# A change to a kernel

A Trainium2 kernel in raw Bass. Each change is traced through the code before it is run; then its result is given, and at the end why.

## The inputs

From the reference program:

~~~python
D_MODEL = 2048
BATCH = 1
SEQ = 256
DEPTH = 1
N_META = 16
CONV_W = D_MODEL // 2
N_CONV_GROUPS = 16
CONV_K = 3
RWKV_W = D_MODEL // 2
HEAD_N = 64
N_RWKV_HEADS = RWKV_W // HEAD_N
DECAY_LORA = 96
AAA_LORA = 96
GATE_LORA = 256
D_FF = 5632
FFN_K = 3
RMS_EPS = 1e-6
GN_EPS = 64e-5
DECAY_SCALE = math.exp(-0.5)
CONV_COLS = 3 * CONV_W
RWKV_COLS = 3 * RWKV_W + DECAY_LORA + AAA_LORA + GATE_LORA
IN_COLS = CONV_COLS + RWKV_COLS
N_MIXERS = 4
HEAD_DIM = 64
N_HEADS = D_MODEL // HEAD_DIM
N_KV_HEADS = N_HEADS // 4
GQA_GROUP = N_HEADS // N_KV_HEADS
WINDOW = 128
Q_BLOCK = 128
DIFF_HEADS = D_MODEL // (2 * HEAD_DIM)
DIFF_V_DIM = 2 * HEAD_DIM
HGRN_HEAD_DIM = 128
HGRN_HEADS = D_MODEL // HGRN_HEAD_DIM
HGRN_CHUNK = 64
IDX_HEADS = 16
IDX_DIM = 64
TOPK_MAX = 256
CONV_WIDTH = 3
NUM_BUCKETS = 32
MAX_DISTANCE = 128
N_SWA = len(range(0, DEPTH, N_MIXERS))
N_DIFF = len(range(1, DEPTH, N_MIXERS))
N_HGRN = len(range(2, DEPTH, N_MIXERS))
SWA_IN = sum(SWA_SPLITS)
def setup_inputs(seed=0):
    out = dict(first_inputs(seed))
    for name, value in second_inputs(seed + 1).items():
        if name != "x":
            out[name + "_2"] = value
    return out
def setup_inputs(seed=0):
    import zlib
    import numpy as np
    out = dict(_drawn_inputs(seed))
    spreads = {}
    factors = {'w_decay_up': 8.0, 'k_k': 7.489, 'ln_x_b': 3.223, 'swa_sinks_2': 5.346}
    for name, (base, spread) in spreads.items():
        noise = np.random.default_rng([zlib.crc32(name.encode()), seed]).standard_normal(out[name].shape)
        drawn = base * np.exp(spread * noise) if base else spread * noise
        out[name] = __import__('jax').numpy.asarray(drawn.astype(out[name].dtype))
    for name, factor in factors.items():
        out[name] = (out[name] * factor).astype(out[name].dtype)
    return out
~~~

## The kernel

This version passes the check below. Parts that the changes do not touch are left out, as marked.

~~~python
import math
from contextlib import ExitStack
import numpy as np
import concourse.bass as bass
from concourse import mybir
F32 = mybir.dt.float32
F32R = mybir.dt.float32r
ALU = mybir.AluOpType
ACT = mybir.ActivationFunctionType
P = 128
D = 2048
KT = D // P
SEQ = 256
N_META = 16
L = SEQ + N_META
# ... lines 16 to 18 left out
RT = RW // P
HEAD = 64
# ... lines 21 to 49 left out
C = 64
CHUNK_LENGTHS = [64, 64, 64, 64, 16]
LEVELS = [6, 6, 6, 6, 4]
SLOTS_OF = [["gram", "turn"] + [part + str(l) for l in range(1, LEVELS[c]) for part in "PJ"] + ["update", "output"]
            for c in range(len(CHUNK_LENGTHS))]
SLOTS_OF[-1] += ["center", "var"]
SLOT = {}
for _c, _names in enumerate(SLOTS_OF):
    for _name in _names:
        SLOT[_c, _name] = len(SLOT)
HALVES = {"gram": 2, "turn": 2, "P1": 1, "J1": 2, "P2": 1, "J2": 2, "P3": 1, "J3": 2, "P4": 1, "J4": 2, "P5": 1,
# ... lines 61 to 67 stand in the diff
for (_c, _name), _s in SLOT.items():
    _k = HALVES_OF[_c].get(_name, 0)
    FILL[_s] = range(_n, _n + _k)
# ... lines 71 to 81 left out
for _ab in WEAVE:
    _parts = []
    for _k in _ab:
        _parts.append(range(_n, _n + _k))
# ... lines 86 to 92 left out
    def add(self):
        self.n = self.n + 1
        return self.n
# ... lines 96 to 100 left out
def program(nc, d):
    with ExitStack() as ctx:
        def sem(name):
            return ctx.enter_context(nc.semaphore(name))
# ... lines 105 to 121 left out
        bones = persistent("bones", [P, P])
        rstd = persistent("rstd", [P, L])
        rstd_post = persistent("rstd_post", [P, L])
        LENT = base[0] - 4 * L
# ... lines 126 to 147 left out
        bk = region("bk", [P, RT, 2, C], 120352)
        lmask = region("lmask", [P, 6, C], 124448)
        gmask = region("gmask", [P, 2, C], 125984)
        identc = region("identc", [P, C], 126496)
        pend = region("pend", [P, len(CHUNK_LENGTHS), RT], 126752)
        center = region("center", [P, P], 126912)
        b_ = region("b", [P, RT, L], 0)
        kn = region("kn", [P, RT, L], 8704)
# ... lines 156 to 170 left out
        ga, gak, grb, grk = chunk_buffer("ga"), chunk_buffer("gak"), chunk_buffer("grb"), chunk_buffer("grk")
        am = [chunk_buffer("am0"), chunk_buffer("am1")]
        ub, vb, bt, kt = chunk_buffer("ub"), chunk_buffer("vb"), chunk_buffer("bt"), chunk_buffer("kt")
# ... lines 174 to 178 left out
        tt = at("tt", [P, RT, C], F32, LENT)
        tn = at("tn", [P, RT, C], F32, LENT + 4 * RT * C)
        qb = at("qb", [P, RT, C], F32, LENT + 8 * RT * C)
        zb = at("zb", [P, RT, C], F32, LENT + 12 * RT * C)
        st = region("st", [P, RT, C], 52224)
# ... lines 184 to 187 left out
        ysq = [region("ysq", [P, RT, C], 95200)] * 3 + [kt, bt]
# ... lines 189 to 218 left out
        ps = ctx.enter_context(nc.psum_tensor("ps", [P, 8, 512], F32))
# ... lines 220 to 236 left out
        dve_step, z_edge_zero = sem("dve_step"), sem("z_edge_zero")
        yv_ready, y_high, y_low = sem("yv_ready"), sem("y_high"), sem("y_low")
        z_ready = sem("z_ready")
# ... lines 240 to 245 stand in the diff
        kt_ready, vb_ready, bt_ready, tn_ready, tt_ready = (sem("kt_ready"), sem("vb_ready"), sem("bt_ready"),
                                                            sem("tn_ready"), sem("tt_ready"))
        am_ready, q_done, q_ready, dn_done, dt_done = (sem("am_ready"), sem("q_done"), sem("q_ready"), sem("dn_done"),
                                                       sem("dt_done"))
        z_done, zb_ready, u_done, u_ready, s_done, st_ready, y_done, y_ready = (
            sem("z_done"), sem("zb_ready"), sem("u_done"), sem("u_ready"), sem("s_done"), sem("st_ready"),
            sem("y_done"), sem("y_ready"))
        keys_ready, bonus_keys_ready, bonus_done, bonus_ready = (sem("keys_ready"), sem("bonus_keys_ready"),
                                                                 sem("bonus_done"), sem("bonus_ready"))
        centered, ysq_ready, spread_done, yroot_ready = (sem("centered"), sem("ysq_ready"), sem("spread_done"),
                                                         sem("yroot_ready"))
# ... lines 257 to 271 left out
        def over(ap, tiles):
            return ap.unsqueeze(1).broadcast_to([ap.shape[0], tiles, ap.shape[1]])
# ... lines 274 to 292 left out
        root_column, inverse_column = root[:, 0:3], root[:, 4:7]
        XSPLIT = {"w_in": 0, "gate_up": 1, "in2": 2, "up2": 3}
        PAIRS = D_FF // 512
# ... lines 296 to 301 stand in the diff
            return sum(LEVELS[:c]) + l + 1
        def inner(c, l):
            return sum(LEVELS[:c]) - c + l
        def turned_level(c, l):
            return sum(LEVELS[:c]) - c + l + 1
        def not_last(c, l):
            return sum(LEVELS[:c]) - 2 * c + l
        def bank(b):
            return ps[:, b, :].rearrange("p (f t) -> p f t", f=RT)
        def grams(b):
            return ps[:, b:b + 2, :].rearrange("p b (f x t) -> p (b f) x t", f=4, x=2)
        HEAD_ROWS = [slice(0, HEAD), slice(HEAD, P)]
        block = ctx.enter_context(nc.Block())
        @block.sync
        def _(sp):
            def tiles_in(j):
                sp.dma_start(h[:, 2 * j:2 * j + 2, :], d["ht"][:, 2 * j:2 * j + 2, :]).then_inc(h_landed[j], 16)
            constants = [(ones, "ones", consts), (table, "table", consts), (onehot, "onehot", consts),
                         (maskrow, "maskrow", consts), (ident, "ident", consts), (bones, "bones", consts),
# ... lines 321 to 357 left out
        def _(pool):
# ... lines 359 to 365 left out
            for s, (name, n) in enumerate(SUMS):
                q0 = SQ0[name]
                def add(k, slot):
                    pool.wait_ge(sq_ready, q0 + k + 1)
                    pool.wait_ge(sq_added, q0 + k)
                    pool.tensor_tensor(sq_sum[:, 0:n], sq_sum[:, 0:n], sq[:, slot, 0:n], ALU.add).then_inc(sq_added, 1)
# ... lines 372 to 391 left out
                for c, m in enumerate(CHUNK_LENGTHS):
                    t0 = T0[c]
                    pool.wait_ge(exp_ready, 2 * c + 2)
# ... lines 395 to 400 stand in the diff
                    pool.tensor_tensor(bk[:, :, 0, 0:m], b_[:, :, t0:t0 + m], pinv[:, :, 0:m], ALU.mult).then_inc(bk_ready, 1)
                    pool.wait_ge(bk_ready, 2 * c + 1)
                    pool.tensor_tensor(bk[:, :, 1, 0:m], z[:, 4:12, 1 + t0:1 + t0 + m], pinv[:, :, 0:m],
# ... lines 404 to 406 left out
        def _(act):
            def high(n, slot):
# ... lines 409 to 415 left out
                act.activation(wh[:, slot], raw[:, slot], ACT.Copy).then_inc(high_ready, 1)
# ... lines 417 to 427 left out
            def take_root(name):
                act.wait_ge(ss_done, SUM[name] + 1)
                if name in OUTPUTS:
# ... lines 431 to 437 left out
                    act.activation(rstd_post[:, 0:n], ps[:, 2, 0:n], ACT.Copy).then_inc(rstd_ready, 1)
# ... lines 439 to 442 left out
            def x_tile(name, k, t0, gain):
                n = TOKENS[name]
                act.activation(x_halves(name)[0][:, k, 0:n], h[:, k, t0:t0 + n], ACT.Copy, scale=vcol(gain, k)).then_inc(x_high, 1)
# ... lines 446 to 493 left out
            def plain(name, evacuate, skipped=0, stops={}, ahead=0, late=0):
                first, per = FIRST[name], CHUNKS[name]
                for g in range(skipped, GROUPS[name]):
# ... lines 497 to 505 left out
                    head = min(count, 1)
# ... lines 507 to 561 left out
            act.activation(rkr[:], kn[:], ACT.Square).then_inc(pre_act, 1)
# ... lines 563 to 568 left out
            def decays(c):
                n, t0 = CHUNK_LENGTHS[c], T0[c]
                if c:
                    act.wait_ge(fac_ready, c)
                    act.wait_ge(bk_ready, 2 * c)
                act.activation(pe1[:, :, 1:n + 1], cum[:, :, t0:t0 + n], ACT.Exp, scale=-DECAY_SCALE).then_inc(exp_ready, 1)
                act.activation(pinv[:, :, 0:n], cum[:, :, t0:t0 + n], ACT.Exp, scale=DECAY_SCALE).then_inc(exp_ready, 1)
# ... lines 576 to 579 left out
            def refill(s):
                g = ENDED.get(s - 2)
                if g in (9, 12):
                    half = (g - 9) // 3
                    act.wait_ge(yv_ready, half + 1)
                    act.activation(ych[:, TILE_HALF[half]], bg[:], ACT.Copy).then_inc(y_high, 1)
                for n in USED[s]:
                    high(n + RING, n % RING)
            def squares_of_y(c):
                n, t0, b = CHUNK_LENGTHS[c], T0[c], bank(7)
                act.wait_ge(centered, c + 1)
                act.activation(ysq[c][:, :, 0:n], b[:, :, 0:n], ACT.Square)
                act.activation(kn[:, :, t0:t0 + n], b[:, :, 0:n], ACT.Copy).then_inc(ysq_ready, 1)
            def spread_of_y(c):
                n = CHUNK_LENGTHS[c]
                act.wait_ge(spread_done, c + 1)
                act.activation(ysq[c][:, :, 0:n], bank(7)[:, :, 0:n], ACT.Sqrt, scale=1.0 / HEAD,
                               bias=gn_eps[:, 0:1]).then_inc(yroot_ready, 1)
            def gates(half):
                act.wait_ge(pre_pe, 7 + half)
                act.wait_ge(bk_ready, 2 * N_RC)
                act.activation(gate[:, TILE_HALF[half]], ps[:, 0:4, 0:LG], ACT.Copy)
                for f in range(4 * half, 4 * half + 4):
                    last = act.activation(gatew[:, f], ps[:, f % 4, 0:LG], ACT.Copy, scale=vcol("ln_w", f))
# ... lines 604 to 613 stand in the diff
                    act.wait_ge(b_turned, c + 1)
                    act.activation(bt[:], bank(5), ACT.Copy).then_inc(bt_ready, 1)
                refill(SLOT[c, "turn"])
# ... lines 617 to 634 stand in the diff
                refill(SLOT[c, "update"])
                act.wait_ge(y_done, c + 1)
                act.activation(kn[:, :, t0:t0 + n], bank(4)[:, :, 0:n], ACT.Copy).then_inc(y_ready, 1)
                refill(SLOT[c, "output"])
                if c == LAST - 1:
# ... lines 640 to 642 left out
            act.activation(yrh[:, :, 0:TA - TG], yg[:, :, 0:TA - TG], ACT.Copy).then_inc(y_high, 1)
            squares_of_y(LAST)
            refill(SLOT[LAST, "center"])
            spread_of_y(LAST)
            refill(SLOT[LAST, "var"])
            act.wait_ge(yg_ready, 2)
            act.activation(yrh[:, :, TA - TG:LG], yg[:, :, TA - TG:LG], ACT.Copy).then_inc(y_high, 1)
# ... lines 650 to 655 left out
            def feed_forward(name, block2):
# ... lines 657 to 663 left out
                def activated(p):
                    act.wait_ge(av_ready, p + P0 + 1)
                    act.activation(acth[:, bass.ds(p * 4, 4), :], av[:], ACT.Copy).then_inc(act_high, 1)
                def low_halves(p, half):
# ... lines 668 to 670 left out
                    act.activation(ups[half][:], ps[:, 4 * half:4 * half + 4, SEQ:2 * SEQ], ACT.Copy).then_inc(ups_ready, 1)
# ... lines 672 to 749 left out
        def _(dve):
            steps = Count()
# ... lines 752 to 754 left out
            def lows(first, count, slot=0):
                for c in range(count):
                    low(first + c, (slot + c) % RING)
# ... lines 758 to 801 left out
            def plain(name, evacuate, skipped=0, stops={}, middles={}, ahead=0, late=0):
                first, per = FIRST[name], CHUNKS[name]
                for g in range(skipped, GROUPS[name]):
# ... lines 805 to 812 left out
                    head = min(count, 1)
# ... lines 814 to 886 left out
            def inverse_lengths(c, half):
                n, t0 = CHUNK_LENGTHS[c], T0[c]
                part = rkr[:, TILE_HALF[half], t0:t0 + n]
                dve.wait_ge(pre_act, 9)
                dve.tensor_scalar(part, part, 1e-12, None, ALU.max).then_inc(dve_step, 1)
                dve.wait_ge(dve_step, steps.add())
                dve.reciprocal(part, part).then_inc(dve_step, 1)
                steps.add()
            def unit_keys(c):
                n, t0 = CHUNK_LENGTHS[c], T0[c]
                dve.wait_ge(dve_step, steps.n)
                dve.scalar_tensor_tensor(kn[:, :, t0:t0 + n], kn[:, :, t0:t0 + n], -1.0, rkr[:, :, t0:t0 + n], ALU.mult,
                                         ALU.mult).then_inc(dve_step, 1)
                dve.wait_ge(dve_step, steps.add())
# ... lines 901 to 945 left out
            lows(49, 3, 1)
            z_read(5)
            lows(52, 1)
# ... lines 949 to 955 stand in the diff
                g = ENDED.get(s - 1)
                if g is None:
                    return
                half, part = divmod(g - 7, 3)
                dve.wait_ge(chunk_used, 8 * (g + 1))
                if part == 2:
# ... lines 962 to 964 left out
                    dve.tensor_tensor(bg[:], ps[:, 0:4, 2:LG + 2], over(rstd[:, TG:L], 4), ALU.mult).then_inc(group_read, 1)
                else:
                    if half:
                        dve.wait_ge(taps_done, half)
                    dve.tensor_tensor((hg if part else cg)[:], ps[:, 0:4, 0:LG + 2], over(rstd[:, TG - 2:L], 4),
                                      ALU.mult).then_inc(group_read, 1)
            def conv_rest(s):
                for age in range(4):
# ... lines 973 to 975 left out
                    half, part = divmod(g - 7, 3)
                    if part == 1 and age == 0:
                        dve.wait_ge(group_read, g + 1)
                        dve.tensor_tensor(cg[:], cg[:], hg[:], ALU.mult).then_inc(dve_step, 1)
                        conv_step[0] = steps.add()
                    elif part == 1 and age == 1:
                        dve.wait_ge(dve_step, conv_step[0])
                        for j in range(4):
                            last = dve.tensor_scalar(cc[:, j], cg[:, j, 0:LG], vcol("conv_w", 4 * half + j), None, ALU.mult)
                        last.then_inc(dve_step, 1)
                        conv_step[0] = steps.add()
                    elif part == 1:
                        tap = age - 1
                        dve.wait_ge(dve_step, conv_step[0])
# ... lines 990 to 995 left out
                        else:
                            last.then_inc(dve_step, 1)
                            conv_step[0] = steps.add()
                    elif part == 2 and age == 0:
# ... lines 1000 to 1002 left out
                    elif part == 2 and age == 2:
# ... lines 1004 to 1010 left out
                for n in USED.get(s - 1, []):
                    low(n + RING, n % RING)
# ... lines 1013 to 1018 stand in the diff
                zr = z[:, 12:20, now]
                r_k = vec[:, VEC["r_k"]:VEC["r_k"] + RT].unsqueeze(2).broadcast_to([P, RT, CHUNK_LENGTHS[c]])
                dve.tensor_tensor(zr, zr, r_k, ALU.mult).then_inc(dve_step, 1)
                dve.wait_ge(dve_step, steps.add())
                dve.tensor_tensor(zr, zr, z[:, 4:12, now], ALU.mult).then_inc(bonus_keys_ready, 1)
            def bonuses(c, b):
                n, now = CHUNK_LENGTHS[c], slice(1 + T0[c], 1 + T0[c] + CHUNK_LENGTHS[c])
                dve.wait_ge(bonus_done, c + 1)
                dve.tensor_tensor(z[:, 20:28, now], z[:, 20:28, now], bank(b)[:, :, 0:n], ALU.mult).then_inc(bonus_ready, 1)
            def inverse_spread(c, half):
                part = ysq[c][:, TILE_HALF[half], 0:CHUNK_LENGTHS[c]]
                dve.wait_ge(yroot_ready, c + 1)
                dve.reciprocal(part, part).then_inc(dve_step, 1)
                steps.add()
            def unit_y(c):
                n, t0 = CHUNK_LENGTHS[c], T0[c]
                dve.wait_ge(dve_step, steps.n)
                dve.tensor_tensor(kn[:, :, t0:t0 + n], kn[:, :, t0:t0 + n], ysq[c][:, :, 0:n], ALU.mult).then_inc(yn_ready, 1)
            def gated_bonus(t0, t1, landed_bonuses):
                dve.wait_ge(pre_act, 11)
                dve.wait_ge(bonus_ready, landed_bonuses)
# ... lines 1040 to 1042 left out
                last.then_inc(dve_step, 1)
                steps.add()
            def gated(t0, t1, units):
                out = yg[:, :, t0 - TG:t1 - TG]
                dve.wait_ge(yn_ready, units)
                dve.tensor_tensor(out, kn[:, :, t0:t1], gatew[:, :, t0 - TG:t1 - TG], ALU.mult).then_inc(dve_step, 1)
                dve.wait_ge(dve_step, steps.add())
                dve.tensor_tensor(out, out, z[:, 20:28, 1 + t0:1 + t1], ALU.add).then_inc(yg_ready, 1)
            for c in range(N_RC):
                s = SLOT[c, "gram"]
                conv_read(s)
                dve.wait_ge(gram_done, 2 * c + 1)
                if c == 0:
                    dve.wait_ge(group_read, 7)
                dve.tensor_tensor(gak[:], grams(6)[:, :, 0], over(gmask[:, 0], RT), ALU.mult)
# ... lines 1058 to 1077 stand in the diff
                    bonus_keys(c)
                refill(s)
                for l in range(1, LEVELS[c]):
                    s = SLOT[c, f"P{l}"]
# ... lines 1082 to 1095 stand in the diff
                    s = SLOT[c, f"J{l}"]
                    conv_read(s)
                    if l < LEVELS[c] - 1:
                        dve.wait_ge(dn_done, not_last(c, l))
                        dve.wait_ge(tn_ready, turned_level(c, l - 1))
                        dve.tensor_tensor(tn[:], tn[:], bank(5), ALU.add).then_inc(tn_ready, 1)
# ... lines 1102 to 1119 stand in the diff
                s = SLOT[c, "output"]
                conv_read(s)
                if c < LAST:
                    dve.wait_ge(s_done, c + 1)
                    ends = pend[:, c].unsqueeze(2).broadcast_to([P, RT, C])
                    if c:
                        dve.wait_ge(st_ready, c)
                        dve.tensor_tensor(st[:], st[:], bank(5), ALU.add).then_inc(dve_step, 1)
                        dve.wait_ge(dve_step, steps.add())
                    dve.tensor_tensor(st[:], st[:] if c else bank(5), ends, ALU.mult).then_inc(st_ready, 1)
                else:
                    gated_bonus(TG, TA, LAST - 1)
                    gated(TG, TA, LAST - 1)
                refill(s)
            s = SLOT[LAST, "center"]
# ... lines 1135 to 1174 left out
            def residual(src, n, t0, k, count, row=None):
                tiles, row = src[:, k:k + count, 0:n], over(rstd_post[:, 0:n] if row is None else row, count)
                dve.tensor_tensor(tiles, tiles, row, ALU.mult).then_inc(dve_step, 1)
                dve.wait_ge(dve_step, steps.add())
# ... lines 1179 to 1310 left out
            def head(i, e):
                return 4 * (2 * (i // 4) + e) + i % 4
# ... lines 1313 to 1375 left out
        def _(pe):
# ... lines 1377 to 1504 left out
            pe.wait_ge(z_ready, 1)
# ... lines 1506 to 1538 left out
            def fill(s):
                for x in FILL[s]:
# ... lines 1541 to 1554 left out
                    for m in range(4):
                        out = ps[:, m, 0:width]
                        w_high, w_low = wh[:, n % RING, kk, m * P:(m + 1) * P], wl[:, n % RING, kk, m * P:(m + 1) * P]
                        pe.matmul(out, w_high, hi, start=(k == 0), stop=False)
                        pe.matmul(out, w_high, lo, start=False, stop=False)
# ... lines 1560 to 1597 stand in the diff
                    pe.wait_ge(pre_act, 10)
                else:
                    pe.wait_ge(group_read, 13)
# ... lines 1601 to 1616 stand in the diff
            for c in range(N_RC):
                n, t0 = CHUNK_LENGTHS[c], T0[c]
                now = fac[c % 2]
                pe.wait_ge(fac_ready, c + 1)
                pe.wait_ge(bk_ready, 2 * c + 2)
                if c:
                    pe.wait_ge(tt_ready, level(c - 1, LEVELS[c - 1] - 1))
                    pe.wait_ge(u_ready, c)
                else:
                    pe.wait_ge(group_read, 6)
                for part in (1, 0):
# ... lines 1628 to 1685 stand in the diff
            chunks_of("w_out", FIRST["w_out"] + 4, 0, 1, y_of, LG, range(0, 4))
            pe.wait_ge(y_low, 4)
            chunks_of("w_out", FIRST["w_out"] + 8, 0, 0, y_of, LG, range(4, 8))
# ... lines 1689 to 1752 left out
            def scores(i):
# ... lines 1754 to 1760 left out
                for b, (q0, cols) in enumerate(((0, slice(0, QB)), (QB, slice(QB, 384)))):
                    for e in range(2):
                        rows = HEAD_ROWS[e]
                        last = pe.matmul(ps[:, 4 + e, cols], qf[rows, i, q0:q0 + QB], kf[rows, g2, 0:QB + q0], start=True, stop=True)
                last.then_inc(s_ready, 1)
            def turn(i):
# ... lines 1767 to 1812 left out
def _chunks(w):
    rows, cols = w.shape
# ... lines 1815 to 1823 left out
def _constants():
# ... lines 1825 to 1832 left out
    identc = lsrc == ldst
    center = np.eye(P) - same_head / HEAD
# ... lines 1835 to 1846 left out
def kernel(**inputs):
# ... lines 1848 to 1861 left out
    heads = a["swa_w_in_2"][0][:, :D].reshape(D, 4, 2, 4, HEAD).transpose(0, 1, 3, 2, 4).reshape(D, D)
# ... lines 1863 to 1892 left out
~~~

## The check

Each version is built for the chip and then run in the instruction-level simulator with its race detector on. The run must end, and the outputs must be finite and agree with the reference within bounds. A version can fail by a data race, a semaphore race, a deadlock, NaN or inf, wrong values, a read of memory that it has not written, or a refusal by the build. The simulator fills memory that was never written with NaN and refuses most reads of bytes that still belong to an earlier tile.

## Change 1, to the kernel above

~~~diff
--- before.py
+++ after.py
@@ -61,7 +61,8 @@
           "J5": 2, "update": 2, "output": 1}
 THIRD_HALVES = {**HALVES, "update": 1, "output": 2}
 LAST_HALVES = {"gram": 2, "turn": 2, "P1": 2, "J1": 2, "J3": 2, "update": 2, "output": 1, "center": 1, "var": 2}
-HALVES_OF = [HALVES, HALVES, THIRD_HALVES, HALVES, LAST_HALVES]
+FIRST_HALVES = {**HALVES, "gram": 3, "turn": 1}
+HALVES_OF = [FIRST_HALVES, HALVES, THIRD_HALVES, HALVES, LAST_HALVES]
 FIRST_FILL = 7 * 8
 FILL, USED, ENDED = {}, {}, {}
 _n = 0
@@ -240,6 +241,9 @@
         stored, second_ready = sem("stored"), sem("second_ready")
         pre_act, pre_dve, pre_pe = sem("pre_act"), sem("pre_dve"), sem("pre_pe")
         exp_ready, fac_ready, bk_ready, zeroed = sem("exp_ready"), sem("fac_ready"), sem("bk_ready"), sem("zeroed")
+        turn_half, k_half, z_half, out_half, state_half = (sem("turn_half"), sem("k_half"), sem("z_half"),
+                                                           sem("out_half"), sem("state_half"))
+        ga_ready = sem("ga_ready")
         gram_done, k_masked, b_masked = sem("gram_done"), sem("k_masked"), sem("b_masked")
         k_turned, am_turned, vb_turned, b_turned = (sem("k_turned"), sem("am_turned"), sem("vb_turned"),
                                                     sem("b_turned"))
@@ -296,6 +300,7 @@
         N_RC = len(CHUNK_LENGTHS)
         T0 = [sum(CHUNK_LENGTHS[:c]) for c in range(N_RC)]
         LAST = N_RC - 1
+        Z_BANK = [7] * LAST + [5]
         TA = T0[LAST - 1]
         TILE_HALF = [slice(0, 4), slice(4, 8)]
         def level(c, l):
@@ -395,6 +400,7 @@
                     pool.wait_ge(keys_ready, c + 1)
                     if c:
                         pool.wait_ge(b_turned, c)
+                        pool.wait_ge(k_turned, c)
                     if m < C:
                         pool.memset(bk[:], 0.0).then_inc(zeroed, 1)
                         pool.wait_ge(zeroed, 1)
@@ -604,10 +610,9 @@
                 last.then_inc(pre_act, 1)
             for c in range(N_RC):
                 n, t0 = CHUNK_LENGTHS[c], T0[c]
+                act.wait_ge(gram_done, 2 * c + 2)
+                act.activation(ga[:], grams(4)[:, :, 0], ACT.Copy).then_inc(ga_ready, 1)
                 refill(SLOT[c, "gram"])
-                if c < LAST:
-                    act.wait_ge(k_turned, c + 1)
-                    act.activation(kt[:], bank(6), ACT.Copy).then_inc(kt_ready, 1)
                 act.wait_ge(vb_turned, c + 1)
                 act.activation(vb[:], bank(4), ACT.Copy).then_inc(vb_ready, 1)
                 if c < LAST:
@@ -617,18 +622,21 @@
                 for l in range(1, LEVELS[c]):
                     act.wait_ge(q_done, inner(c, l))
                     act.activation(qb[:], bank(4), ACT.Copy).then_inc(q_ready, 1)
-                    if l == 1:
-                        act.wait_ge(z_done, c + 1)
-                        act.activation(zb[:], bank(7), ACT.Copy).then_inc(zb_ready, 1)
+                    if l == 1 and c < LAST:
+                        decays(c + 1)
+                    if l == 2 and c < LAST:
+                        act.wait_ge(k_turned, c + 1)
+                        act.activation(kt[:], bank(5), ACT.Copy).then_inc(kt_ready, 1)
                     if l == 2 and c:
                         squares_of_y(c - 1)
                     if l == 3 and c:
                         spread_of_y(c - 1)
-                    if l == 2 and c < LAST:
-                        decays(c + 1)
                     if c == LAST and l >= 2:
                         gates(l - 2)
                     refill(SLOT[c, f"P{l}"])
+                    if l == LEVELS[c] - 1:
+                        act.wait_ge(z_done, c + 1)
+                        act.activation(zb[:], bank(Z_BANK[c]), ACT.Copy).then_inc(zb_ready, 1)
                     refill(SLOT[c, f"J{l}"])
                 act.wait_ge(u_done, c + 1)
                 act.activation(ub[:], bank(7), ACT.Copy).then_inc(u_ready, 1)
@@ -949,7 +957,7 @@
             z_shift(5)
             lows(53, 2, 1)
             factors(0)
-            lows(55, 5, 3)
+            lows(55, 4, 3)
             z_read(6)
             dve.wait_ge(bias_stored, 16)
             def conv_read(s):
@@ -1013,6 +1021,8 @@
             def level_matrix(c, l):
                 if l == 2:
                     dve.wait_ge(tt_ready, level(c, 0))
+                if l == 1:
+                    dve.wait_ge(ga_ready, c + 1)
                 dve.tensor_tensor(am[l % 2][:], ga[:], over(lmask[:, l], RT), ALU.mult).then_inc(am_ready, 1)
             def bonus_keys(c):
                 now = slice(1 + T0[c], 1 + T0[c] + CHUNK_LENGTHS[c])
@@ -1058,20 +1068,18 @@
                 dve.tensor_tensor(grk[:], grams(6)[:, :, 1], over(gmask[:, 1], RT), ALU.mult).then_inc(k_masked, 1)
                 dve.wait_ge(gram_done, 2 * c + 2)
                 dve.tensor_tensor(am[0][:], grams(4)[:, :, 0], over(lmask[:, 0], RT), ALU.mult).then_inc(am_ready, 1)
-                dve.tensor_copy(ga[:], grams(4)[:, :, 0]).then_inc(dve_step, 1)
-                ga_step = steps.add()
                 dve.tensor_tensor(grb[:], grams(4)[:, :, 1], over(gmask[:, 1], RT), ALU.mult).then_inc(b_masked, 1)
                 if c == 0:
                     z_shift(6)
-                dve.wait_ge(am_ready, level(c, 0))
-                dve.tensor_tensor(tt[:], am[0][:], over(identc[:], RT), ALU.add).then_inc(tt_ready, 1)
-                dve.wait_ge(dve_step, ga_step)
                 level_matrix(c, 1)
+                if c == 0:
+                    lows(59, 1, 3)
                 refill(s)
                 s = SLOT[c, "turn"]
                 conv_read(s)
                 dve.wait_ge(am_turned, c + 1)
                 dve.tensor_tensor(tn[:], bank(7), over(identc[:], RT), ALU.add).then_inc(tn_ready, 1)
+                dve.tensor_tensor(tt[:], bank(6), over(identc[:], RT), ALU.add).then_inc(tt_ready, 1)
                 if c:
                     bonus_keys(c - 1)
                 if c == LAST:
@@ -1082,14 +1090,14 @@
                     conv_read(s)
                     if l + 1 < LEVELS[c]:
                         level_matrix(c, l + 1)
+                    if c and l == 1:
+                        bonuses(c - 1, 7)
                     if l == 3 and c < LAST:
                         factors(c + 1)
                     if c < 2 and l in (2, 5):
                         unit_keys(2 * c + 1 + l // 5)
                     if c and l == 4:
                         inverse_spread(c - 1, 1)
-                    if c and l == 5:
-                        bonuses(c - 1, 7)
                     refill(s)
                     if c < 2 and l in (1, 4):
                         inverse_lengths(2 * c + 1 + l // 4, 0)
@@ -1102,18 +1110,18 @@
                     dve.wait_ge(dt_done, inner(c, l))
                     dve.wait_ge(tt_ready, level(c, l - 1))
                     dve.tensor_tensor(tt[:], tt[:], bank(6), ALU.add).then_inc(tt_ready, 1)
-                    if c and l == 3:
-                        inverse_spread(c - 1, 0)
+                    if c == LAST and l == 1:
+                        bonuses(c, 4)
                     if 0 < c < LAST and l == 4:
                         unit_y(c - 1)
                     refill(s)
+                    if c and l == 3:
+                        inverse_spread(c - 1, 0)
                     if c < 2 and l in (1, 4):
                         inverse_lengths(2 * c + 1 + l // 4, 1)
                 s = SLOT[c, "update"]
                 conv_read(s)
                 if c == LAST:
-                    bonuses(c - 1, 7)
-                    bonuses(c, 5)
                     inverse_spread(c - 1, 1)
                     unit_y(c - 1)
                 refill(s)
@@ -1560,38 +1568,22 @@
                         last = pe.matmul(out, w_low, hi, start=False, stop=(x < 96 and k == KT - 1))
                     if kk:
                         last.then_inc(chunk_used, 1)
-            def heads(b, terms, done, n=C, rows=C):
-                for f in range(RT):
-                    for x, (lhs, rhs) in enumerate(terms):
-                        for e in range(2):
-                            last = pe.matmul(ps[64 * e:64 * e + rows, b, C * f:C * f + n], lhs(f)[HEAD_ROWS[e]],
-                                             rhs(f)[HEAD_ROWS[e]], start=(x == 0), stop=(x == len(terms) - 1))
-                last.then_inc(done, 1)
-            def product(c, l):
-                pe.wait_ge(am_ready, level(c, l))
-                pe.wait_ge(tn_ready, turned_level(c, l - 1))
-                heads(4, [(lambda f: am[l % 2][:, f], lambda f: tn[:, f])], q_done)
-            def join(c, l):
-                pe.wait_ge(q_ready, inner(c, l))
-                pe.wait_ge(tt_ready, level(c, l - 1))
-                if l < LEVELS[c] - 1:
-                    heads(5, [(lambda f: tt[:, f], lambda f: qb[:, f])], dn_done)
-                heads(6, [(lambda f: qb[:, f], lambda f: tt[:, f])], dt_done)
-            def over_heads(b, lhs, rhs, c, done):
-                n = CHUNK_LENGTHS[c]
-                for f in range(RT):
-                    for rows in HEAD_ROWS:
-                        last = pe.matmul(ps[rows, b, C * f:C * f + n], lhs[rows, rows], rhs(f)[rows], start=True, stop=True)
-                last.then_inc(done, 1)
-            def centers(c):
-                pe.wait_ge(y_ready, c + 1)
-                over_heads(7, center, lambda f: kn[:, f, T0[c]:T0[c] + CHUNK_LENGTHS[c]], c, centered)
-            def spreads(c):
-                pe.wait_ge(ysq_ready, c + 1)
-                over_heads(7, bones, lambda f: ysq[c][:, f, 0:CHUNK_LENGTHS[c]], c, spread_done)
-            def bonus_sums(c, b):
-                pe.wait_ge(bonus_keys_ready, c + 1)
-                over_heads(b, bones, lambda f: z[:, 12 + f, 1 + T0[c]:1 + T0[c] + CHUNK_LENGTHS[c]], c, bonus_done)
+            def head(b, f, lhs, rhs, crossed=False, start=True, stop=True, n=C, rows=C):
+                for e in range(2):
+                    o = 64 * (1 - e if crossed else e)
+                    last = pe.matmul(ps[o:o + rows, b, C * f:C * f + n], lhs[HEAD_ROWS[e]], rhs[HEAD_ROWS[e]], start=start,
+                                     stop=stop)
+                return last
+            def head_sum(b, f, c, lhs, rhs):
+                for rows in HEAD_ROWS:
+                    last = pe.matmul(ps[rows, b, C * f:C * f + CHUNK_LENGTHS[c]], lhs[rows, rows], rhs[rows], start=True, stop=True)
+                return last
+            def center_of(b, c, f):
+                return head_sum(b, f, c, center, kn[:, f, T0[c]:T0[c] + CHUNK_LENGTHS[c]])
+            def spread_of(b, c, f):
+                return head_sum(b, f, c, bones, ysq[c][:, f, 0:CHUNK_LENGTHS[c]])
+            def bonus_of(b, c, f):
+                return head_sum(b, f, c, bones, z[:, 12 + f, 1 + T0[c]:1 + T0[c] + CHUNK_LENGTHS[c]])
             def gates(half):
                 pe.wait_ge(gup_landed, 16)
                 if half:
@@ -1601,16 +1593,6 @@
                 per_tile(0, half, lambda f, k: gup[:, k, f * P:(f + 1) * P],
                          lambda f, k: z[:, 2 + k, 1 + TG:1 + L], LG, 2)
             def finish(c, name):
-                if c and name == "J1":
-                    pe.wait_ge(zb_ready, c + 1)
-                    centers(c - 1)
-                if c and name == "J2":
-                    spreads(c - 1)
-                if c and name == ("J4" if c < LAST else "J3"):
-                    pe.wait_ge(yroot_ready, c)
-                    bonus_sums(c - 1, 7)
-                    if c == LAST:
-                        bonus_sums(c, 5)
                 if c == LAST and name in ("P2", "P3"):
                     gates(("P2", "P3").index(name))
                 fill(SLOT[c, name])
@@ -1628,58 +1610,209 @@
                     if c and part == 0:
                         pe.wait_ge(y_ready, c)
                         pe.wait_ge(st_ready, c)
-                    for f in range(RT):
+                    for f in (0, 4, 1, 5, 2, 6, 3, 7):
                         for e in range(2):
-                            last = pe.matmul(ps[HEAD_ROWS[e], 4 + 2 * part + f // 4, P * (f % 4):P * (f % 4 + 1)],
+                            rows = HEAD_ROWS[1 - e if (f < 4) == (part == 1) else e]
+                            last = pe.matmul(ps[rows, 4 + 2 * part + f // 4, P * (f % 4):P * (f % 4 + 1)],
                                              bk[HEAD_ROWS[e], f, part], now[HEAD_ROWS[e], f].rearrange("p x t -> p (x t)"),
                                              start=True, stop=True)
                     last.then_inc(gram_done, 1)
                 finish(c, "gram")
-                pe.wait_ge(k_masked, c + 1)
+                def turn_b(f):
+                    return head(5, f, bk[:, f, 0], identc, f >= 4)
+                def turn_k(f):
+                    return head(5, f, bk[:, f, 1], identc, f < 4)
+                def turn_v(f):
+                    return head(4, f, z[:, 20 + f, 1 + t0:1 + t0 + n], identc, f < 4, rows=n)
+                def matrix_turned():
+                    pe.wait_ge(k_masked, c + 1)
+                    pe.wait_ge(am_ready, level(c, 0))
+                    for f in range(RT):
+                        head(7, f, am[0][:, f], identc)
+                        last = head(6, f, identc, am[0][:, f], True)
+                    last.then_inc(am_turned, 1)
+                if c == 0:
+                    matrix_turned()
+                pe.wait_ge(ga_ready, c + 1)
+                pe.wait_ge(b_masked, c + 1)
+                pe.wait_ge(z_ready, 7)
+                for f in range(4):
+                    if c < LAST:
+                        turn_b(f)
+                    last = turn_v(f)
+                last.then_inc(turn_half, 1)
+                if c:
+                    matrix_turned()
+                pe.wait_ge(turn_half, c + 1)
+                for f in range(4, RT):
+                    v_last = turn_v(f)
+                    if c < LAST:
+                        last = turn_b(f)
+                v_last.then_inc(vb_turned, 1)
                 if c < LAST:
-                    heads(6, [(lambda f: bk[:, f, 1], lambda f: identc[:])], k_turned)
-                pe.wait_ge(am_ready, level(c, 0))
-                heads(7, [(lambda f: am[0][:, f], lambda f: identc[:])], am_turned)
-                pe.wait_ge(b_masked, c + 1)
-                if c == 0:
-                    heads(5, [(lambda f: bk[:, f, 0], lambda f: identc[:])], b_turned)
-                    pe.wait_ge(z_ready, 7)
-                heads(4, [(lambda f: z[:, 20 + f, 1 + t0:1 + t0 + n], lambda f: identc[:])], vb_turned, rows=n)
-                if 0 < c < LAST:
-                    heads(5, [(lambda f: bk[:, f, 0], lambda f: identc[:])], b_turned)
+                    last.then_inc(b_turned, 1)
                 finish(c, "turn")
                 for l in range(1, LEVELS[c]):
+                    final = l == LEVELS[c] - 1
+                    def product(f):
+                        return head(4, f, am[l % 2][:, f], tn[:, f], True)
+                    def z_chunk(f):
+                        return head(Z_BANK[c], f, gak[:, f], vb[:, f], start=(f == 0), stop=(c == 0 and f == RT - 1))
+                    def z_state(f):
+                        return head(Z_BANK[c], f, now[:, f, 0], st[:, f], f < 4, start=False, stop=(f == 3))
+                    pe.wait_ge(am_ready, level(c, l))
+                    pe.wait_ge(tn_ready, turned_level(c, l - 1))
                     if l == 1:
                         pe.wait_ge(vb_ready, c + 1)
-                    product(c, l)
-                    if l == 1:
-                        terms = [(lambda f: gak[:, f], lambda f: vb[:, f])]
                         if c:
-                            terms.append((lambda f: now[:, f, 0], lambda f: st[:, f]))
-                        heads(7, terms, z_done)
+                            pe.wait_ge(bonus_keys_ready, c)
+                        for f in range(RT):
+                            last = product(f)
+                            if c:
+                                b_last = bonus_of(7, c - 1, f)
+                        last.then_inc(q_done, 1)
+                        if c:
+                            b_last.then_inc(bonus_done, 1)
+                    elif l == 2:
+                        if c:
+                            pe.wait_ge(bonus_ready, c if c < LAST else N_RC)
+                        for f in range(4):
+                            product(f)
+                            if c < LAST:
+                                k_last = turn_k(4 + f)
+                        if c < LAST:
+                            k_last.then_inc(k_half, 1)
+                        for f in range(4):
+                            last = product(4 + f)
+                            if c:
+                                c_last = center_of(7, c - 1, f)
+                        last.then_inc(q_done, 1)
+                        if c < LAST:
+                            pe.wait_ge(k_half, c + 1)
+                        for f in range(4):
+                            if c < LAST:
+                                k_last = turn_k(f)
+                            if c:
+                                c_last = center_of(7, c - 1, 4 + f)
+                        if c < LAST:
+                            k_last.then_inc(k_turned, 1)
+                        if c:
+                            c_last.then_inc(centered, 1)
+                    elif l == 3:
+                        if c:
+                            pe.wait_ge(ysq_ready, c)
+                        for f in range(RT):
+                            last = product(f)
+                            if c:
+                                s_last = spread_of(7, c - 1, f)
+                        last.then_inc(q_done, 1)
+                        if c:
+                            s_last.then_inc(spread_done, 1)
+                        if c == LAST:
+                            for f in range(RT):
+                                z_chunk(f)
+                            for f in range(4, RT):
+                                z_last = z_state(f)
+                            z_last.then_inc(z_half, 1)
+                    elif l == 4:
+                        if c:
+                            pe.wait_ge(yroot_ready, c)
+                        for f in range(RT):
+                            last = product(f)
+                            z_last = z_chunk(f)
+                        last.then_inc(q_done, 1)
+                        if c == 0:
+                            z_last.then_inc(z_done, 1)
+                    else:
+                        for f in range(RT):
+                            last = product(f)
+                            if c and f >= 4:
+                                z_last = z_state(f)
+                        last.then_inc(q_done, 1)
+                        if c:
+                            z_last.then_inc(z_half, 1)
                     finish(c, f"P{l}")
+                    pe.wait_ge(q_ready, inner(c, l))
+                    pe.wait_ge(tt_ready, level(c, l - 1))
                     if l == 1 and c < LAST:
+                        pe.wait_ge(bt_ready, c + 1)
+                    if l == 2 and c < LAST:
                         pe.wait_ge(kt_ready, c + 1)
-                        pe.wait_ge(bt_ready, c + 1)
-                    join(c, l)
+                    if final and c:
+                        pe.wait_ge(z_half, c)
+                    for f in range(RT):
+                        last = head(6, f, qb[:, f], tt[:, f])
+                        if not final:
+                            n_last = head(5, f, tt[:, f], qb[:, f], True)
+                        elif c and f < 4:
+                            z_last = z_state(f)
+                    last.then_inc(dt_done, 1)
+                    if not final:
+                        n_last.then_inc(dn_done, 1)
+                    elif c:
+                        z_last.then_inc(z_done, 1)
+                    if c == LAST and l == 1:
+                        pe.wait_ge(bonus_keys_ready, N_RC)
+                        for f in range(RT):
+                            b_last = bonus_of(4, c, f)
+                        b_last.then_inc(bonus_done, 1)
                     finish(c, f"J{l}")
+                def out_state(f):
+                    return head(4, f, st[:, f], now[:, f, 1, 0:n], start=(f == 0), stop=False, n=n)
+                def out_keys(f, start=False):
+                    return head(4, f, vb[:, f], grk[:, f, 0:n], f < 4, start=start, stop=False, n=n)
+                def out_update(f):
+                    return head(4, f, ub[:, f], grb[:, f, 0:n], f >= 4, start=False, stop=(f == RT - 1), n=n)
+                def state_keys(f):
+                    return head(5, f, kt[:, f], vb[:, f], f < 4, start=(f == 0), stop=False)
+                def state_update(f):
+                    return head(5, f, bt[:, f], ub[:, f], f >= 4, start=False, stop=(f == 3))
                 pe.wait_ge(tt_ready, level(c, LEVELS[c] - 1))
                 pe.wait_ge(zb_ready, c + 1)
-                if c:
-                    pe.wait_ge(bonus_ready, c)
-                heads(7, [(lambda f: tt[:, f], lambda f: zb[:, f])], u_done)
+                if c == LAST:
+                    pe.wait_ge(yroot_ready, c)
+                for f in range(RT):
+                    last = head(7, f, tt[:, f], zb[:, f], True)
+                    if c:
+                        out_state(f)
+                last.then_inc(u_done, 1)
                 finish(c, "update")
+                for f in range(4):
+                    out_keys(4 + f, c == 0 and f == 0)
+                    if c < LAST:
+                        state_keys(f)
                 pe.wait_ge(u_ready, c + 1)
-                terms = [(lambda f: vb[:, f], lambda f: grk[:, f, 0:n]), (lambda f: ub[:, f], lambda f: grb[:, f, 0:n])]
-                if c:
-                    terms.insert(0, (lambda f: st[:, f], lambda f: now[:, f, 1, 0:n]))
-                heads(4, terms, y_done, n=n)
+                for f in range(4):
+                    o_last = out_update(f)
+                    if c < LAST:
+                        s_last = state_update(4 + f)
+                o_last.then_inc(out_half, 1)
                 if c < LAST:
-                    heads(5, [(lambda f: kt[:, f], lambda f: vb[:, f]), (lambda f: bt[:, f], lambda f: ub[:, f])], s_done)
+                    s_last.then_inc(state_half, 1)
+                pe.wait_ge(out_half, c + 1)
+                if c < LAST:
+                    pe.wait_ge(state_half, c + 1)
+                for f in range(4):
+                    out_keys(f)
+                    if c < LAST:
+                        state_keys(4 + f)
+                for f in range(4):
+                    o_last = out_update(4 + f)
+                    if c < LAST:
+                        s_last = state_update(f)
+                o_last.then_inc(y_done, 1)
+                if c < LAST:
+                    s_last.then_inc(s_done, 1)
                 finish(c, "output")
-            centers(LAST)
+            pe.wait_ge(y_ready, N_RC)
+            for f in range(RT):
+                last = center_of(7, LAST, f)
+            last.then_inc(centered, 1)
             fill(SLOT[LAST, "center"])
-            spreads(LAST)
+            pe.wait_ge(ysq_ready, N_RC)
+            for f in range(RT):
+                last = spread_of(7, LAST, f)
+            last.then_inc(spread_done, 1)
             fill(SLOT[LAST, "var"])
             pe.wait_ge(yroot_ready, N_RC)
             pe.wait_ge(bonus_ready, N_RC)
~~~

### Trace

1. Hunks in order.
- FIRST_HALVES: chunk 0 takes 3 fill halves in "gram" and 1 in "turn".
- Six semaphores are added: turn_half, k_half, z_half, out_half, state_half, ga_ready.
- Z_BANK is 7 for chunks 0 to 3 and 5 for chunk 4.
- Pool also waits on k_turned before rewriting bk.
- ACT copies ga from banks 4 and 5. The kt copy moves to level 2 and reads bank 5, decays moves to level 1, and zb moves to the final level.
- DVE: the low of chunk 59 is delayed, ga_ready is awaited, tt is built from bank 6, and bonuses and inverse_spread move.
- PE: heads becomes per-f `head` with a `crossed` flag. Products, turns, z, state, output, center, spread and bonus are interleaved.

2. Fill counts. Chunk 0 gave 2+2 halves and now gives 3+1, so the total before P1 is the same. Chunk 56 finishes in gram and 57 in turn. `lows(55, 4, 3)` covers 55 to 58, and `lows(59, 1, 3)` keeps the order before `refill(s)`, which starts later chunks. The slot pattern (49 at 1, 52 at 0, 53 at 1, 55 at 3) fits a ring of 4, where 59 is slot 3. RING and `low` are left out. Chunk 59 is not consumed until later slots, so the order holds.

3. Do the half-swaps agree? Call N the normal layout; A swaps f>=4; A' swaps f<4.
- Gram part 0 swaps f>=4, so ga, am and grb are A. Part 1 swaps f<4, so gak and grk are A'.
- Bank 7 turned gives tn in A. `head(6, f, identc, am[0][:, f], True)` gives am0 itself crossed, so tt is A'.
- Product: A with A, crossed, gives qb in A'. Bank 6: qb with tt gives A', added to tt. Bank 5: tt with qb, crossed, gives A, added to tn.
- vb and kt are A'; bt is A. z_chunk: gak with vb gives A'. z_state: N with N, crossed for f<4, gives A'.
- u: tt with zb, crossed, gives ub in A. out_keys (A', crossed f<4) and out_update (A, crossed f>=4) both give N; the state terms do too.
Each contraction has matching halves, so no head is mixed.

4. Do different row tiles write one bank and quadrant together? The Trainium skill (PSUM) says two TensorE writes from different row tiles of one tiling mode into one bank and quadrant collide when nothing orders them.
- Turn: bank 5 takes f<4 uncrossed and bank 4 takes f<4 crossed. Both flip only after `pe.wait_ge(turn_half, c + 1)`.
- Level 2: turn_k 4 to 7 uncrossed, then 0 to 3 crossed after k_half.
- z: chunk terms and z_state 4 to 7 are uncrossed. z_state 0 to 3 crosses after `pe.wait_ge(z_half, c)`, with increments at c = 1, 2, 3, 4, giving 1 to 4.
- Output: bank 4 is uncrossed first and bank 5 crossed first; both flip after out_half and state_half.
- Bank 4 in chunk 4: crossed product, q_ready, uncrossed bonus, then `bonus_ready` at N_RC before the next crossed product.
All changes of direction are separated by completions.

5. Accumulation bits. z_chunk starts only at f=0, both halves, and clears bank 7 (bank 5 in chunk 4); later f finds clear bits and overwrites. No start=True write enters that bank before z_done. In output with c=0, out_keys(4) starts the bank, out_update(0) overwrites clear bits, and out_keys(0) then accumulates. With c>0, out_state(0) starts. State starts at state_keys(0); state_update(4) overwrites and state_keys(4) adds later. The last write carries stop in each group. With n=16 in chunk 4, columns 64f to 64f+15 stay disjoint.

6. PSUM reuse against readers.
- Bank 7 in chunk 1: tn read, tn_ready, bonus; DVE reads it, and bonus_ready 1 precedes center; ysq_ready 1 precedes spread; yroot_ready 1 precedes z; zb_ready 2 precedes u.
- Chunk 4: u waits yroot_ready 4; z sits in bank 5 after tn_ready for level 2.
- Bank 5: the level-1 dn waits bt_ready. Level 2 turn_k waits tn_ready, then dn waits kt_ready.
- Bank 6: matrix_turned waits k_masked; dt waits tt_ready level(c,0).
Each has a printed wait.

7. Counts and blocking. bonus_done is 1, 2, 3 in chunks 1 to 3, then 4 and 5 in chunk 4; DVE consumes 4 in P1 and 5 in J1, and PE asks for 5 in level 2. z_done gets one per chunk, at level 4 for c=0 and at the final join otherwise. decays(c+1) at level 1 waits fac_ready c+1 and bk_ready 2c+2, both already required by the gram. k_turned comes from level 2 and feeds kt and the pool; factors(c+1) at level 3 does not block level 2. No cycle appears.

8. SBUF lifetimes. dt_done is posted before the last head(5) reads tt, so could DVE write tt early? DVE first waits dn_done for non-final levels; the final level has no head(5). bk is held by k_turned. am[0] is rewritten for level 2 only after am_turned. ysq[3] is kt, written in chunk 4 after centered 4, behind the state reads of chunk 3 on PE. In chunk 4 vb rows 16 to 63 hold older finite gram data, and zeroed bk rows null them. tt receives no read before tt_ready.

9. The ga copy. ACT waits `gram_done, 2 * c + 2` and reads `grams(4)[:, :, 0]`; DVE waits for the same value and reads `grams(4)` for am[0] and grb. Nothing orders the two engines on banks 4 and 5. The Trainium skill's PSUM page counts ScalarE read against VectorE read as a collision on silicon. The bytes are only read, so an ordinary memory race does not exist; values are final, and PE overwrites only after ga_ready and b_masked. Whether the detector applies the bank rule to two reads is not shown by the printed lines. This is the open risk, and if it counts it is met in chunk 0.

10. inverse_spread(c-1, 0) after refill in J3 still precedes part 1 in P4 or update, and unit_y waits `steps.n`. Removing the ga step also removes its count, so dve_step stays aligned.

11. Weighing. Layouts, bits, counts and reuse close. The riskiest new access is the concurrent ACT and DVE read of banks 4 and 5: its data hazard closes with `pe.wait_ge(ga_ready, c + 1)` and b_masked, but the bank rule for reads does not. The forecast is a pass, with a PSUM bank conflict as the main alternative.

Verdict before the run: it passes the check (chance of passing: 62 in 100).

### Result

The version failed with a data race.

~~~text
PsumBankConflict: PSUM bank conflict (core 0): Activation READ(ps) and the earlier DVE READ(ps) both use PSUM bank 4, partitions 0-31, and nothing orders them: the earlier instruction is DVE instruction #154 and engine Activation is only synchronized with DVE instructions through #146.
Prior Instruction I-3446 : DVE TensorTensor out=[dt.float32@grb_set:[[512, 128], [1, 512]]] in=[dt.float32@ps_set+2112:[[4096, 128], [128, 8], [1, 64]], dt.float32@gmask_set+64:[[128, 128], [0, 8], [1, 64]]] op=AluOpType.mult  update:S[b_masked]++1
Current Instruction I-1068 : ACT Activation wait:S[gram_done]>=2 out=[dt.float32@ga_set:[[512, 128], [1, 512]]] in=[dt.float32@ps_set+2048:[[4096, 128], [128, 8], [1, 64]], 0, 1, 0] func=ActivationFunctionType.Copy  update:S[ga_ready]++1
~~~

## Trying a fix

Step 9 of the trace already names this. ACT I-1068 copies `ga` from bank 4 at `gram_done` 2, while DVE #154, the `grb` product, also reads it; ACT follows DVE only through #146. The copy must start after `b_masked` reaches c + 1.

~~~diff
--- before.py
+++ after.py
@@ -612,4 +612,5 @@
                 n, t0 = CHUNK_LENGTHS[c], T0[c]
                 act.wait_ge(gram_done, 2 * c + 2)
+                act.wait_ge(b_masked, c + 1)
                 act.activation(ga[:], grams(4)[:, :, 0], ACT.Copy).then_inc(ga_ready, 1)
                 refill(SLOT[c, "gram"])
~~~

`b_masked` follows both DVE reads of banks 4 and 5, and PE rewrites them only after `ga_ready`. DVE reaches `b_masked` before it awaits `ga_ready`, so the printed waits form no cycle. `b_masked` rises once per chunk, so c + 1 fits. The other ACT and DVE bank reads have separating waits. The risk is a later fault in the interleaved accumulation groups, or in left-out lines, that chunk 0 has hidden; a pass remains likelier. Chance of passing: 76 in 100.

The patched version passed the check.

The run confirms that one more ACT wait clears the conflict, and the patched version passes; it was not run on a chip. The patch cures the fault and keeps the `ga` copy on ACT, giving up that copy's overlap with DVE's reads for `am[0]` and `grb`. The cause's "must start after `b_masked`" is too strong: ordering ACT's read first, with DVE waiting on `ga_ready` before its two reads, would also separate them.

## Why change 1 failed

The Trainium skill's PSUM page decides the case: no two engines may use one bank and quadrant at once. It reports a ScalarE read against a VectorE read raising `PSUM_COLLISION`, even at disjoint columns. On the chip, reads that overlap in time would raise that error and mostly return wrong data. Before the change DVE made all three reads of `grams(4)` itself, so the rule for two engines did not apply between them.

The trace in hindsight. Step 9 found the exact pair and the rule, then left open whether the detector applies it to two reads, and step 11 turned that into a pass. The check text names a race detector, and the PSUM page includes reads against reads. With equal waits on `gram_done` and no semaphore that orders ACT's read against DVE's reads, the conflict in chunk 0 could be seen before the run.

In the patched version ACT waits on `b_masked` too, which orders its read after both DVE reads.

To carry over. When a PSUM access moves to another engine, check that semaphores, directly or through a chain of waits, order it against every access of the same bank and quadrant by any other engine, reads included, even at disjoint columns. Between two reads, either order will do.
